# A change to a kernel

A Trainium2 kernel in raw Bass. Each change is traced through the code before it is run; then its result is given, and at the end why.

## The inputs

From the reference program:

~~~python
D_MODEL = 1024
BATCH = 1
SEQ = 256
DEPTH = 2
D_MIX = D_MODEL
MLSTM_HEADS = 4
MLSTM_DQK = D_MODEL // 8
MLSTM_DV = D_MODEL // 8
MLSTM_WIDTH = MLSTM_HEADS * MLSTM_DV
CONV_WIDTH = D_MIX - MLSTM_WIDTH
CONV_K = 3
CHUNK = 64
N_GROUPS = 4
EXPERTS_PER_GROUP = 4
TOP_K = 2
D_EXPERT = D_MODEL // 2
ALPHA = (2 * DEPTH) ** 0.25
BETA = (8 * DEPTH) ** -0.25
LN_EPS = 1e-5
IN_SIZES = (MLSTM_HEADS * MLSTM_DQK, MLSTM_HEADS * MLSTM_DQK, MLSTM_WIDTH, MLSTM_WIDTH,
            MLSTM_HEADS, MLSTM_HEADS, CONV_WIDTH, CONV_WIDTH, CONV_WIDTH)
D_IN = sum(IN_SIZES)
kernel_name = 'hybrid_mlstm_shortconv_hiermoe_deepnorm_adaln'
_drawn_inputs = setup_inputs
def setup_inputs(seed: int = 0) -> dict:
    key = jax.random.key(seed)
    ks = jax.random.split(key, 24)
    nrm = jax.random.normal
    H = MLSTM_HEADS
    G, E, F = N_GROUPS, EXPERTS_PER_GROUP, D_EXPERT
    x = nrm(ks[0], (BATCH, SEQ, D_MODEL), jnp.float32)
    c = nrm(ks[1], (BATCH, D_MODEL), jnp.float32)
    w_ada = nrm(ks[2], (DEPTH, D_MODEL, 6 * D_MODEL)) * (0.2 * D_MODEL ** -0.5)
    b_ada = 0.02 * nrm(ks[3], (DEPTH, 6 * D_MODEL))
    w_in = nrm(ks[4], (DEPTH, D_MODEL, D_IN)) * D_MODEL ** -0.5
    b_i = 0.1 * nrm(ks[5], (DEPTH, H))
    b_f = jnp.linspace(3.0, 6.0, H)[None, :] + 0.1 * nrm(ks[6], (DEPTH, H))
    b_gates = jnp.concatenate([b_i, b_f], axis=-1)
    mh_norm_w = 1.0 + 0.02 * nrm(ks[7], (DEPTH, MLSTM_WIDTH))
    w_conv = nrm(ks[8], (DEPTH, CONV_K, CONV_WIDTH)) * CONV_K ** -0.5
    w_out = nrm(ks[9], (DEPTH, D_MIX, D_MODEL)) * (BETA * D_MIX ** -0.5)
    ln1_g = 1.0 + 0.02 * nrm(ks[10], (DEPTH, D_MODEL))
    ln1_b = 0.02 * nrm(ks[11], (DEPTH, D_MODEL))
    w_grp = nrm(ks[12], (DEPTH, D_MODEL, G)) * D_MODEL ** -0.5
    b_grp = 0.01 * nrm(ks[13], (DEPTH, G))
    w_router = nrm(ks[14], (DEPTH, D_MODEL, G * E)) * D_MODEL ** -0.5
    b_router = 0.01 * nrm(ks[15], (DEPTH, G * E))
    w_gate = nrm(ks[16], (DEPTH, G, E, D_MODEL, F)) * D_MODEL ** -0.5
    w_up = nrm(ks[17], (DEPTH, G, E, D_MODEL, F)) * D_MODEL ** -0.5
    w_down = nrm(ks[18], (DEPTH, G, E, F, D_MODEL)) * (BETA * F ** -0.5)
    ln2_g = 1.0 + 0.02 * nrm(ks[19], (DEPTH, D_MODEL))
    ln2_b = 0.02 * nrm(ks[20], (DEPTH, D_MODEL))
    return {'x': x, 'c': c, 'w_ada': w_ada, 'b_ada': b_ada, 'w_in': w_in, 'b_gates': b_gates,
            'mh_norm_w': mh_norm_w, 'w_conv': w_conv, 'w_out': w_out, 'ln1_g': ln1_g,
            'ln1_b': ln1_b, 'w_grp': w_grp, 'b_grp': b_grp, 'w_router': w_router,
            'b_router': b_router, 'w_gate': w_gate, 'w_up': w_up, 'w_down': w_down,
            'ln2_g': ln2_g, 'ln2_b': ln2_b}
def setup_inputs(seed=0):
    import zlib
    import numpy as np
    out = dict(_drawn_inputs(seed))
    spreads = {}
    factors = {'mh_norm_w': 8.0, 'b_grp': 23.018, 'b_router': 20.486}
    for name, (base, spread) in spreads.items():
        noise = np.random.default_rng([zlib.crc32(name.encode()), seed]).standard_normal(out[name].shape)
        drawn = base * np.exp(spread * noise) if base else spread * noise
        out[name] = jnp.asarray(drawn.astype(out[name].dtype))
    for name, factor in factors.items():
        out[name] = (out[name] * factor).astype(out[name].dtype)
    return out
~~~

## The kernel

This version passes the check below. Parts that the changes do not touch are left out, as marked.

~~~python
from contextlib import ExitStack
import concourse.bass as bass
from concourse import mybir
ACT = mybir.ActivationFunctionType
ALU = mybir.AluOpType
AX = mybir.AxisListType
F32 = mybir.dt.float32
BF16 = mybir.dt.bfloat16
I32 = mybir.dt.int32
P = 128
HEADS = 4
EPS = 1e-5
CAP = 64
MASKED = -1e30
def trunk_kernel(nc, x, c, w_ada, b_ada, w_in, b_gates, mh_norm_w, w_conv, w_out, ln1_g, ln1_b,
                 w_grp, b_grp, w_router, b_router, w_gate, w_up, w_down, ln2_g, ln2_b, out):
    _, SEQ, D = x.shape
    DEPTH = w_in.shape[0]
    G, E, _, F = w_gate.shape[1:]
    T = SEQ // P
    KC = D // P
    FC = F // P
    DK = D // 8
    WM = HEADS * DK
    CH = WM // P
    EXPERTS = G * E
    PAIRS = EXPERTS // 2
    ROUNDS = SEQ // CAP
    NMOD = 6 * D // P
    ALPHA = float((2 * DEPTH) ** 0.25)
    SCALE = float(DK) ** -0.5
    assert T == 2 and DK == P and WM == 512 and 2 * CAP == P and CH == HEADS and F == 512
    RING = 6
    COLS = 512
    ADA_UNIT = [0, 1, 2, 3, 6, 7, 9, 10, 12, 13, 19, 20]
    PROJ_UNIT = [4, 5, 8, 11, 14, 15, 16]
    WOUT_UNIT = [17, 18]
    MOE = 21
    UNITS = MOE + 6 * PAIRS
    NBLK = 24
    COL_GATES = 4 * WM
    PROJ_COL = [0, WM, 2 * WM, 3 * WM, COL_GATES + 8 + WM, COL_GATES + 8 + 2 * WM, COL_GATES + 8]
    ADA_COL = [COLS * i for i in (0, 1, 2, 3, 6, 7, 4, 5, 8, 9, 10, 11)]
    GATE1, GATE2 = 6, 10
    WEIGHED = range(4, 12)
    ctx = ExitStack()
    with ctx:
        def sb(name, shape, dt=F32):
            return ctx.enter_context(nc.sbuf_tensor(name, shape, dt))
        def sem(name):
            return ctx.enter_context(nc.semaphore(name))
        bank = [ctx.enter_context(nc.psum_tensor(f"bank{i}", [P, COLS], F32)) for i in range(8)]
# ... lines 53 to 57 left out
        before = sb("before", [P, P])
# ... lines 59 to 67 left out
        zeros = sb("zeros", [P, COLS], BF16)
# ... lines 69 to 74 left out
        ln_g = sb("ln_g", [P, D])
        ln_b = sb("ln_b", [P, D])
        gate_row = sb("gate_row", [P, D])
# ... lines 78 to 81 left out
        X = sb("X", [P, T, D])
# ... lines 83 to 107 left out
        stats = sb("stats", [P, T, 2, 6])
        mv = sb("mv", [P, T, 2])
        var = sb("var", [P, 8])
        lnv = sb("lnv", [P, 8])
        rstd = sb("rstd", [P, 8])
# ... lines 113 to 130 left out
        both = sb("both", [P, T, E])
# ... lines 132 to 142 left out
        dn = kT[:, :, :].rearrange("p h s -> p (h s)")
# ... lines 144 to 147 left out
        x_landed = sem("x_landed")
        c_landed = sem("c_landed")
        cols_landed = sem("cols_landed")
        small_landed = [sem(f"small_landed{l}") for l in range(DEPTH)]
        route_landed = sem("route_landed")
        rows_landed = sem("rows_landed")
        consts = sem("consts")
        const_step = sem("const_step")
        dve_consts = sem("dve_consts")
        weighed = sem("weighed")
        cT_ready, cond_ready, cols_ready, cols_copied = sem("cT_ready"), sem("cond_ready"), sem("cols_ready"), sem("cols_copied")
        ada_sum, ada_part, ada_ext = sem("ada_sum"), sem("ada_part"), sem("ada_ext")
        mod_ready, gate_row_ready = sem("mod_ready"), sem("gate_row_ready")
        xT_ready, uT_act, uT_dve = sem("xT_ready"), sem("uT_act"), sem("uT_dve")
# ... lines 162 to 166 left out
        score_done, prob_ready, pv_done = sem("score_done"), sem("prob_ready"), sem("pv_done")
        hvar_ready, hrs_ready, h_ready, hT_done, hT_copied = sem("hvar_ready"), sem("hrs_ready"), sem("h_ready"), sem("hT_done"), sem("hT_copied")
        mix_done, var_ready, rs_ready, x_ready = sem("mix_done"), sem("var_ready"), sem("rs_ready"), sem("x_ready")
        logT_done, logT_copied, logit_done = sem("logT_done"), sem("logT_copied"), sem("logit_done")
        dif_ready, dexp_ready, mask_ready, pos_done = sem("dif_ready"), sem("dexp_ready"), sem("mask_ready"), sem("pos_done")
        pmax_ready, pmaxT_done, flag_ready = sem("pmax_ready"), sem("pmaxT_done"), sem("flag_ready")
        y_done = sem("y_done")
        dve_step, act_step = sem("dve_step"), sem("act_step")
        stored = sem("stored")
        class ExpertSems:
            def __init__(self, tag):
                self.disp = sem(f"disp_built{tag}")
                self.dispw = sem(f"dispw_built{tag}")
# ... lines 180 to 185 left out
                self.hh = sem(f"hidden_ready{tag}")
                self.hT = sem(f"hiddenT_done{tag}")
                self.hTc = sem(f"hiddenT_copied{tag}")
                self.cT = sem(f"combineT_done{tag}")
                self.cTc = sem(f"combineT_copied{tag}")
                self.down = sem(f"down_done{tag}")
                self.dn_act = sem(f"down_act{tag}")
                self.dn_dve = sem(f"down_dve{tag}")
                self.added = sem(f"pair_added{tag}")
        main = ExpertSems("")
        over = [ExpertSems(f"_over{l}") for l in range(DEPTH)]
        over_landed = [[sem(f"over_landed{l}_{j}") for j in range(6)] for l in range(DEPTH)]
        wg_all = w_gate.rearrange("l g e (i m p j) f -> p (l g e i) m (j f)", p=P, i=2, j=2)
        wu_all = w_up.rearrange("l g e (i m p j) f -> p (l g e i) m (j f)", p=P, i=2, j=2)
# ... lines 200 to 208 left out
        def slot(l, u):
            return (l * UNITS + u) % RING
        def arrived(eng, l, u, more=0):
            eng.wait_ge(landed[slot(l, u)], 16 * ((l * UNITS + u) // RING + 1) + 16 * more)
        def ada_turn(l, i):
            return 4 * l + i
        def weighed_sums(i):
            return part[:, i % 2, :] if i >= GATE2 else acc[:, i - 4, :]
        def blocks_before(u):
            return [4, 8, 10, 12, 16, 20, 24][u]
# ... lines 219 to 232 left out
        def expert_released(eng, n, j):
            if j < 4:
                eng.wait_ge((main.gate, main.up)[j // 2], 2 * n + j % 2 + 1)
            else:
                eng.wait_ge(main.down, 3 * n + 2 * (j % 2) + 1)
        def expert_dma(eng, l, p, j, s, signal):
            rows = 4 if j < 4 else 2
            first = (l * EXPERTS + 2 * p) * (rows // 2)
            both = slice(first, first + rows) if isinstance(first, int) else bass.ds(first, rows)
            src = (wg_all, wu_all, wd_all)[j // 2][:, both, j % 2, :]
            dst = ring[s][:, :, :].rearrange("p (e r) n -> p e (r n)", e=rows)
            eng.dma_start(dst, src).then_inc(signal, 16)
        def rows_of(c):
            o = c // 2 % 2 * COLS + c // 4 * SEQ
            return slice(o + c % 2, o + SEQ, 2)
        def load_gates(eng, l):
            eng.dma_start(b_gates_col[:, l:l + 1], b_gates[l].rearrange("(k a) -> k a", a=1)).then_inc(small_landed[l], 16)
            eng.dma_start(w_gates_sb[:, l, :, :], w_in[l].rearrange("(k p) n -> p k n", p=P)[:, :, COL_GATES:COL_GATES + 8]).then_inc(small_landed[l], 16)
        block = ctx.enter_context(nc.Block())
        @block.sync
        def _(sp):
            sp.dma_start(c_rows, c.rearrange("a (k p) -> (a k) p", p=P)).then_inc(c_landed, 16)
            for l in range(DEPTH):
                sp.dma_start(b_ada_rows[:, l, :], b_ada[l].rearrange("(k p) -> k p", p=P)).then_inc(cols_landed, 16)
                sp.dma_start(w_conv_rows[:, l, :], w_conv[l].rearrange("k (c p) -> (k c) p", p=P)).then_inc(cols_landed, 16)
                sp.dma_start(b_moe_rows[:, l, :], b_ada[l, 3 * D:5 * D].rearrange("(r n) -> r n", n=COLS)).then_inc(cols_landed, 16)
            for l in range(DEPTH):
                for u in range(MOE):
                    if l == 0 and u == PROJ_UNIT[0]:
                        for t in range(T):
                            sp.dma_start(X[:, t, :], x[0, t * P:(t + 1) * P, :]).then_inc(x_landed, 16)
                    if l * UNITS + u >= RING:
                        prev = (l, u - RING) if u >= RING else (l - 1, UNITS + u - RING)
                        released(sp, *prev)
                    sp.dma_start(ring[slot(l, u)][:, :, :], unit_source(l, u)).then_inc(landed[slot(l, u)], 16)
                for p in range(PAIRS):
                    for j in range(6):
                        released(sp, l, MOE + 6 * p + j - RING)
                        expert_dma(sp, l, p, j, slot(l, MOE + j), landed[slot(l, MOE + j)])
                sp.wait_ge(flag_ready, l + 1)
                more = sp.value_load(flag[0:1, l:l + 1])
                with sp.If(more != 0):
                    sp.wait_ge(main.down, 3 * PAIRS * (l + 1))
                    with sp.Fori(0, ROUNDS - 1) as r:
                        with sp.Fori(0, PAIRS) as p:
                            for j in range(6):
                                sp.wait_ge(over[l].down, 3 * (r * PAIRS + p))
                                expert_dma(sp, l, p, j, slot(l, MOE + j), over_landed[l][j])
                    sp.wait_ge(over[l].down, 3 * (ROUNDS - 1) * PAIRS)
            for t in range(T):
                sp.wait_ge(x_ready, 2 * T * (DEPTH - 1) + T + t + 1)
                sp.dma_start(out[0, t * P:(t + 1) * P, :], X[:, t, :]).then_inc(stored, 16)
            sp.wait_ge(stored, 16 * T)
        @block.gpsimd
        def _(pool):
            def select(t, pattern, base, cm, op, fill):
                return pool.affine_select(out=t, in_=t, compare_op=op, fill=fill, base=base,
                                          pattern=pattern, channel_multiplier=cm)
            def load_rows(l, which):
                g, b = ((ln1_g, ln1_b), (ln2_g, ln2_b))[which]
                gt = (2, 5)[which]
                pool.dma_start(gate_row[:, :], b_ada[l, gt * D:(gt + 1) * D].partition_broadcast(P)).then_inc(rows_landed, 16)
                pool.dma_start(ln_g[:, :], g[l].partition_broadcast(P)).then_inc(rows_landed, 16)
                pool.dma_start(ln_b[:, :], b[l].partition_broadcast(P)).then_inc(rows_landed, 16)
                if which == 0:
                    pool.dma_start(mh_w[:, :], mh_norm_w[l].partition_broadcast(P)).then_inc(rows_landed, 16)
            def load_route(i):
                pool.dma_start(b_route_row[:, i, 0:G], b_grp[i].partition_broadcast(P)).then_inc(route_landed, 16)
                pool.dma_start(b_route_row[:, i, G:G + EXPERTS], b_router[i].partition_broadcast(P)).then_inc(route_landed, 16)
                for c in range(0, KC, 2):
                    o = rows_of(c).start
# ... lines 304 to 351 left out
        def _(pe):
# ... lines 353 to 380 left out
            def ada_units(l, first, n):
                for i in range(first, first + n):
                    ada_unit(l, i)
                    if i > first:
                        ada_extract(l, i - 1)
                ada_extract(l, first + n - 1)
            def transpose_x(ready, value, step, cols):
                for t in range(T):
                    pe.wait_ge(ready, value + t * step)
                    for kc in range(KC):
                        o = (kc % 2) * SEQ + t * P
                        last = pe.transpose(bank[kc // 2][:, o:o + P], X[:, t, cols(kc)], ident[:, :])
                        if kc % 2 and t == T - 1:
                            last.then_inc(xT_ready, 1)
            def wait_block(l, b):
                if b >= 4:
                    if b - 4 < 16:
                        pe.wait_ge(proj_act, 16 * l + b - 3)
                    else:
                        pe.wait_ge(proj_dve, 8 * l + b - 19)
            def in_quarters(bk, weights, done):
                pe.matmul(bank[bk][:, 0:SEQ], zeros[:, 0:P], zeros[:, 0:SEQ], start=True, stop=False, skip_group_check=True)
                n = weights.shape[2]
                for kc in range(KC):
                    g = kc % 4
                    last = pe.matmul(bank[bk][32 * g:32 * g + n, 0:SEQ], weights[:, kc, :], uT[:, kc, :], start=False,
                                     stop=(kc >= 4), tile_position=(0, 32 * g), skip_group_check=True)
                last.then_inc(done, 1)
            def proj_block(l, u, b0, q):
                w = ring[slot(l, PROJ_UNIT[u])]
                wait_block(l, b0 + q)
                for kc in range(KC):
                    last = pe.matmul(bank[4 + (b0 + q) % 4][:, 0:SEQ], w[:, kc, q * P:(q + 1) * P],
                                     uT[:, kc, :], start=(kc == 0), stop=(kc == KC - 1))
                last.then_inc(proj_done, 1)
            def proj_channels(l, u, b0):
                arrived(pe, l, PROJ_UNIT[u])
                for q in range(4):
                    proj_block(l, u, b0, q)
# ... lines 420 to 425 left out
                        last = pe.matmul(bank[4 + (b0 + t) % 4][:, :], uT[:, kc, t * P:(t + 1) * P],
                                         w[:, kc, :], start=(kc == 0), stop=(kc == KC - 1))
                    last.then_inc(proj_done, 1)
            def gather(S, n, b):
                pe.wait_ge(S.disp, n + 1)
                if S is main and n % PAIRS:
                    pe.wait_ge(S.dn_act, n - 1)
                    pe.wait_ge(S.dn_dve, n - 1)
                for kc in range(KC):
                    for t in range(T):
                        last = pe.matmul(bank[6 + kc // 4][:, (kc % 4) * P:(kc % 4 + 1) * P],
                                         X[:, t, rows_of(kc)], disp[b][:, t, :],
                                         start=(t == 0), stop=(t == T - 1))
                    if kc % 4 == 3:
                        last.then_inc(S.gath, 1)
            def gate_up(bk, b, s, here, done):
                for h in range(2):
                    here(h)
                    for k in range(4):
                        for j in range(2):
                            last = pe.matmul(bank[bk][CAP * j:CAP * (j + 1), :], xg[b][:, 4 * h + k, CAP * j:CAP * (j + 1)],
                                             ring[s[h]][:, 4 * j + k, :], start=(h == 0 and k == 0),
                                             stop=(h == 1 and k == 3), tile_position=(0, CAP * j))
                    last.then_inc(done, 1)
            def hidden_T(S, n):
                pe.wait_ge(S.hh, n + 1)
                for f in range(FC):
                    last = pe.transpose(bank[6][:, f * P:(f + 1) * P], hh[:, f // 2 * SEQ + f % 2:(f // 2 + 1) * SEQ:2],
                                        ident[:, :])
                last.then_inc(S.hT, 1)
            def combine_T(S, n, b):
                pe.wait_ge(S.dispw, n + 1)
                for t in range(T):
                    last = pe.transpose(bank[7][:, t * P:(t + 1) * P], dispw[b][:, t, :], ident[:, :])
                last.then_inc(S.cT, 1)
            def down(S, n, s, here):
                def part_of(h, half):
                    for i in range(2):
                        f = 2 * h + i
                        for j in range(2):
                            last = pe.matmul(bank[6 + half][CAP * j:CAP * (j + 1), :], hhT[:, f, CAP * j:CAP * (j + 1)],
                                             ring[s[h]][:, 4 * j + 2 * i + half, :],
                                             start=(f == 0), stop=(f == FC - 1), tile_position=(0, CAP * j))
                    return last
                pe.wait_ge(S.hTc, n + 1)
                here(0)
                part_of(0, 0)
                pe.wait_ge(S.cTc, n + 1)
                part_of(0, 1).then_inc(S.down, 1)
                here(1)
                part_of(1, 0).then_inc(S.down, 1)
                part_of(1, 1).then_inc(S.down, 1)
            def combine(S, n, b, half):
                if half == 0:
                    pe.wait_ge(S.cTc, n + 1)
                pe.wait_ge((S.dn_act, S.dn_dve)[half], n + 1)
                for t in range(T):
                    last = pe.matmul(bank[2 * t + half][:, :], combT[b][:, t * P:(t + 1) * P],
                                     dn[:, half * COLS:(half + 1) * COLS], start=False, stop=False,
                                     skip_group_check=True)
                if half:
                    last.then_inc(S.added, 1)
            def pair(l, p):
                n, b = PAIRS * l + p, p % 2
                s = [slot(l, MOE + j) for j in range(6)]
                pe.wait_ge(main.xg_act, n + 1)
                pe.wait_ge(main.xg_dve, n + 1)
                gate_up(4, b, s[0:2], lambda i: arrived(pe, l, MOE + i, p), main.gate)
                if p + 1 < PAIRS:
                    gather(main, n + 1, 1 - b)
                if p == 0:
                    pe.wait_ge(flag_ready, l + 1)
                gate_up(5, b, s[2:4], lambda i: arrived(pe, l, MOE + 2 + i, p), main.up)
                if p:
                    combine(main, n - 1, 1 - b, 0)
                if p + 1 < PAIRS:
                    pe.wait_ge(main.xg_act, n + 2)
                    pe.wait_ge(main.xg_dve, n + 2)
                else:
                    pe.wait_ge(main.dn_dve, n)
                combine_T(main, n, b)
                hidden_T(main, n)
                if p:
                    combine(main, n - 1, 1 - b, 1)
                down(main, n, s[4:6], lambda i: arrived(pe, l, MOE + 4 + i, p))
            pe.wait_ge(consts, 1)
# ... lines 512 to 522 left out
            pe.wait_ge(cond_ready, 1)
            for l in range(DEPTH):
                ada_units(l, 0, 4)
                if l == 0:
                    transpose_x(x_landed, 16 * T, 0, lambda kc: slice(kc * P, (kc + 1) * P))
                else:
                    transpose_x(x_ready, 2 * T * l - T + 1, 1, lambda kc: slice(kc * P, (kc + 1) * P))
                pe.wait_ge(uT_act, 8 * l + 4)
                pe.wait_ge(uT_dve, 8 * l + 4)
                pe.wait_ge(small_landed[l], 16 * 2)
                in_quarters(3, w_gates_sb[:, l, :, :], gates_done)
                arrived(pe, l, PROJ_UNIT[0])
                proj_block(l, 0, 0, 0)
                pe.wait_ge(const_step, 28)
                pe.wait_ge(gates_copied, l + 1)
                pe.matmul(bank[3][0:8, SEQ:2 * SEQ], fold[:, 0:8], quarters[:, :], start=True, stop=True).then_inc(gates_ready, 1)
                for q in range(1, 4):
                    proj_block(l, 0, 0, q)
# ... lines 541 to 593 left out
                for i in (4, 5, 8, 9):
                    ada_extract(l, i)
                pe.wait_ge(x_ready, 2 * T * l + T)
                transpose_x(x_ready, 2 * T * l + 1, 1, rows_of)
                pe.wait_ge(uT_act, 8 * l + 8)
                pe.wait_ge(uT_dve, 8 * l + 8)
                pe.wait_ge(route_landed, 16 * 10 * DEPTH)
                in_quarters(6, w_route_sb[:, l, :, :], logT_done)
                for b in range(4):
                    pe.matmul(bank[b][:, :], zeros[:, 0:P], zeros[:, :], start=True, stop=False, skip_group_check=True)
                pe.wait_ge(logT_copied, l + 1)
                for t in range(T):
                    last = pe.matmul(bank[6][:, SEQ + 32 * t:SEQ + 32 * t + G + EXPERTS], quarters[:, t * P:(t + 1) * P],
                                     fold[:, :], start=True, stop=True)
                last.then_inc(logit_done, 1)
                pe.wait_ge(mask_ready, l + 1)
                pe.matmul(bank[6][:, 0:EXPERTS], before[:, :], mask[:, 0, :], start=True, stop=True)
                pe.matmul(bank[6][:, EXPERTS:2 * EXPERTS], ones[:, :], mask[:, 0, :], start=True, stop=False)
                pe.matmul(bank[6][:, EXPERTS:2 * EXPERTS], before[:, :], mask[:, 1, :],
                          start=False, stop=True).then_inc(pos_done, 1)
                ada_extract(l, GATE2)
                ada_extract(l, GATE2 + 1)
                gather(main, PAIRS * l, 0)
                pe.wait_ge(gate_row_ready, 4 * l + 4)
                pe.wait_ge(pmax_ready, l + 1)
                pe.transpose(bank[5][0:1, 0:P], pmax[:, :], ident[:, :]).then_inc(pmaxT_done, 1)
                for p in range(PAIRS):
                    pair(l, p)
                for half in range(2):
                    combine(main, PAIRS * (l + 1) - 1, (PAIRS - 1) % 2, half)
                more = pe.value_load(flag[0:1, l:l + 1])
                with pe.If(more != 0):
                    S = over[l]
                    s = [slot(l, MOE + j) for j in range(6)]
                    with pe.Fori(0, ROUNDS - 1) as r:
                        with pe.Fori(0, PAIRS) as p:
# ... lines 630 to 632 left out
                            pe.wait_ge(S.xg_dve, n + 1)
                            here = lambda j: pe.wait_ge(over_landed[l][j], 16 * n + 16)
                            gate_up(4, 0, s[0:2], lambda i: here(i), S.gate)
                            gate_up(5, 0, s[2:4], lambda i: here(2 + i), S.up)
                            hidden_T(S, n)
                            combine_T(S, n, 0)
                            down(S, n, s[4:6], lambda i: here(4 + i))
                            combine(S, n, 0, 0)
                            combine(S, n, 0, 1)
                pe.matmul(bank[0][:, :], zeros[:, 0:P], zeros[:, :], start=False, stop=True,
                          skip_group_check=True).then_inc(y_done, 1)
        @block.scalar
        def _(act):
            steps = [0]
            def link(ins):
                steps[0] += 1
                ins.then_inc(act_step, 1)
                act.wait_ge(act_step, steps[0])
            def ada_copies(l, first, n):
                for i in range(first, first + n):
                    act.wait_ge(ada_sum, ada_turn(l, i) + 1)
                    if 12 * l + i >= 2:
                        act.wait_ge(ada_ext, 12 * l + i - 1)
                    act.activation(part[:, i % 2, :], bank[4 + i % 2][:, :], ACT.Copy).then_inc(ada_part, 1)
            def modulate(l, which):
                for kc in (2, 3, 6, 7):
                    act.wait_ge(xT_ready, 8 * l + 4 * which + kc // 2 + 1)
                    act.activation(uT[:, kc, :], bank[kc // 2][:, (kc % 2) * SEQ:(kc % 2 + 1) * SEQ], ACT.Identity,
                                   bias=mod[:, 2 * which, kc:kc + 1], scale=mod[:, 2 * which + 1, kc:kc + 1]).then_inc(uT_act, 1)
            def rsqrt(first, n, ready, value, done):
                act.wait_ge(ready, value)
                link(act.activation(lnv[:, first:first + n], var[:, first:first + n], ACT.Ln))
                act.activation(rstd[:, first:first + n], lnv[:, first:first + n], ACT.Exp, scale=-0.5).then_inc(done, 1)
            def ln_rsqrt(l, which, t):
                rsqrt(t, 1, var_ready, T * (2 * l + which) + t + 1, rs_ready)
            def xg_half(S, n, b):
                act.wait_ge(S.gath, 2 * n + 1)
                for kc in range(4):
                    last = act.activation(xg[b][:, kc, :], bank[6][:, kc * P:(kc + 1) * P], ACT.Identity,
                                          bias=mod[:, 2, kc:kc + 1], scale=mod[:, 3, kc:kc + 1])
                last.then_inc(S.xg_act, 1)
            def silu(S, n):
                act.wait_ge(S.gate, 2 * n + 2)
                act.wait_ge(S.hh, n)
                act.activation(sg, bank[4][:, :], ACT.Silu).then_inc(S.sg, 1)
            def copies(S, n):
                act.wait_ge(S.hT, n + 1)
                act.activation(hb[:, 0, :], bank[6][:, :], ACT.Copy).then_inc(S.hTc, 1)
                act.wait_ge(S.down, 3 * n + 2)
                act.activation(dn[:, 0:COLS], bank[6][:, :], ACT.Copy).then_inc(S.dn_act, 1)
            load_gates(act, 0)
            act.wait_ge(cT_ready, 1)
            for kc in range(KC):
                last = act.activation(cond[:, kc, :], bank[6][:, 256 + kc:257 + kc].to_broadcast([P, 32]), ACT.Silu)
            last.then_inc(cond_ready, 1)
            act.preload_act_table_set("natural_log_exp_and_others")
            for l in range(DEPTH):
# ... lines 690 to 714 left out
                for q in range(CH):
                    act.wait_ge(proj_done, NBLK * l + 13 + q)
                    act.activation(ccT[:, q, :], bank[4 + q][:, 0:SEQ], ACT.Copy).then_inc(proj_act, 1)
                rsqrt(0, T * HEADS, hvar_ready, l + 1, hrs_ready)
                for b in range(2):
                    act.wait_ge(hT_done, 2 * l + b + 1)
                    act.activation(mixT[:, 2 * b:2 * b + 2, :], bank[4 + b][:, :].rearrange("p (h s) -> p h s", h=2),
                                   ACT.Copy).then_inc(hT_copied, 1)
                ln_rsqrt(l, 0, 0)
                ln_rsqrt(l, 0, 1)
                act.wait_ge(mod_ready, 2 * l + 2)
                modulate(l, 1)
                act.wait_ge(dif_ready, l + 1)
                act.activation(dexp[:, :, :], dif[:, :, :], ACT.Exp).then_inc(dexp_ready, 1)
                xg_half(main, PAIRS * l, 0)
                for p in range(PAIRS):
                    n = PAIRS * l + p
                    silu(main, n)
                    if p + 1 < PAIRS:
# ... lines 734 to 749 left out
        def _(dve):
            steps = [0]
            def link(ins):
                steps[0] += 1
                ins.then_inc(dve_step, 1)
                dve.wait_ge(dve_step, steps[0])
            def modulate(l, which):
                for kc in (0, 1, 4, 5):
                    dve.wait_ge(xT_ready, 8 * l + 4 * which + kc // 2 + 1)
                    dve.tensor_scalar(uT[:, kc, :], bank[kc // 2][:, (kc % 2) * SEQ:(kc % 2 + 1) * SEQ],
                                      mod[:, 2 * which + 1, kc:kc + 1], mod[:, 2 * which, kc:kc + 1],
                                      ALU.mult, ALU.add).then_inc(uT_dve, 1)
            def newton(first, n, ready, value):
                dve.wait_ge(ready, value)
                if n == 1:
                    link(dve.scalar_tensor_tensor(out=nt[:, first:first + 1], in0=rstd[:, first:first + 1], scalar=var[:, first:first + 1],
                                                  in1=rstd[:, first:first + 1], op0=ALU.mult, op1=ALU.mult))
                else:
                    link(dve.tensor_tensor(nt[:, first:first + n], rstd[:, first:first + n], rstd[:, first:first + n], ALU.mult))
                    link(dve.tensor_tensor(nt[:, first:first + n], nt[:, first:first + n], var[:, first:first + n], ALU.mult))
                link(dve.tensor_scalar(nt[:, first:first + n], nt[:, first:first + n], -0.5, 1.5, ALU.mult, ALU.add))
                link(dve.tensor_tensor(rstd[:, first:first + n], rstd[:, first:first + n], nt[:, first:first + n], ALU.mult))
            def ada_weigh(l, i):
# ... lines 773 to 775 left out
                for kc in range(1, KC):
                    ins = dve.scalar_tensor_tensor(out=sums, in0=w[:, kc, :], scalar=cond[:, kc, 0:1], in1=sums,
                                                   op0=ALU.mult, op1=ALU.add)
                    if kc < KC - 1:
                        link(ins)
                ins.then_inc(weighed, 1)
            def gate_rows(l, which):
                for half in range(2):
                    dve.wait_ge(ada_ext, 12 * l + (4, 10)[which] + half + 1)
                    cols = slice(half * COLS, (half + 1) * COLS)
                    if which == 0:
                        dve.scalar_tensor_tensor(out=gate_row[:, cols], in0=bank[4 + half][:, :], scalar=1.0,
                                                 in1=gate_row[:, cols], op0=ALU.add, op1=ALU.add).then_inc(gate_row_ready, 1)
                    else:
                        dve.tensor_scalar(gate2[:, cols], bank[4 + half][:, :], 1.0, None, ALU.add).then_inc(gate_row_ready, 1)
            def gate_row_2(l):
                dve.wait_ge(rows_landed, 16 * 7 * (l + 1))
                dve.wait_ge(gate_row_ready, 4 * l + 4)
                link(dve.tensor_tensor(gate_row[:, :], gate_row[:, :], gate2, ALU.add))
            def shift_scale(l):
                dve.wait_ge(ada_ext, 12 * l + 10)
                dve.tensor_tensor(mod[:, 2, :], bank[6][:, 2 * KC:3 * KC], b_ada_col[:, l, 3 * KC:4 * KC], ALU.add)
                dve.scalar_tensor_tensor(out=mod[:, 3, :], in0=bank[6][:, 4 * KC:5 * KC], scalar=1.0,
                                         in1=b_ada_col[:, l, 4 * KC:5 * KC], op0=ALU.add, op1=ALU.add).then_inc(mod_ready, 1)
            def residual_norm(l, which, between=None):
                def add(t, half):
                    if which == 0:
                        dve.wait_ge(mix_done, 4 * l + 2 * half + t + 1)
                    elif half == 0 and t == 0:
                        dve.wait_ge(y_done, l + 1)
                    cols = slice(half * COLS, (half + 1) * COLS)
                    link(dve.tensor_tensor(tmp[:, :], bank[2 * t + half][:, :], gate_row[:, cols], ALU.mult))
                    link(dve.scalar_tensor_tensor(out=X[:, t, cols], in0=X[:, t, cols], scalar=ALPHA,
                                                  in1=tmp[:, :], op0=ALU.mult, op1=ALU.add))
                    link(dve.bn_stats(stats[:, t, half, :], X[:, t, cols]))
                def moments(t):
                    link(dve.bn_aggr(mv[:, t, :], stats[:, t, :, :].rearrange("p a b -> p (a b)")))
                    dve.tensor_scalar(var[:, t:t + 1], mv[:, t, 1:2], EPS, None, ALU.add).then_inc(var_ready, 1)
                def centre(t):
                    link(dve.scalar_tensor_tensor(out=X[:, t, :], in0=X[:, t, :], scalar=mv[:, t, 0:1],
                                                  in1=ln_g[:, :], op0=ALU.subtract, op1=ALU.mult))
                def finish(t):
                    newton(t, 1, rs_ready, T * (2 * l + which) + t + 1)
                    dve.scalar_tensor_tensor(out=X[:, t, :], in0=X[:, t, :], scalar=rstd[:, t:t + 1],
                                             in1=ln_b[:, :], op0=ALU.mult, op1=ALU.add).then_inc(x_ready, 1)
                add(0, 0)
                if which == 0:
                    add(1, 0)
                add(0, 1)
                moments(0)
                centre(0)
                if which == 0:
                    finish(0)
                    add(1, 1)
                else:
                    add(1, 0)
                    finish(0)
                    add(1, 1)
                moments(1)
                centre(1)
                finish(1)
                if between:
                    between()
                    dve.wait_ge(mod_ready, 2 * l + 2)
            def first_of(value, biggest, chosen):
                link(dve.tensor_tensor(sc[:, :, :], value, biggest.to_broadcast([P, T, E]), ALU.is_equal))
                link(dve.tensor_tensor(sc[:, :, :], sc[:, :, :], prefer[:, :].unsqueeze(1).to_broadcast([P, T, E]), ALU.mult))
                link(dve.tensor_reduce(scm[:, :, :], sc[:, :, :], AX.X, ALU.max))
                link(dve.tensor_tensor(chosen, sc[:, :, :], scm[:, :, :].to_broadcast([P, T, E]), ALU.is_equal))
            def halves(e0):
                for j in range(2):
                    e = e0 + j
                    yield slice(CAP * j, CAP * (j + 1)), slice(e, e + 1) if isinstance(e, int) else bass.ds(e, 1)
            def build_disp(S, e0, b):
                for half, e in halves(e0):
                    for t in range(T):
                        last = dve.tensor_scalar(disp[b][:, t, half], slots[:, :], pos[:, t, e], None, ALU.is_equal)
                last.then_inc(S.disp, 1)
            def build_dispw(S, e0, b):
                for half, e in halves(e0):
                    for t in range(T):
                        last = dve.tensor_scalar(dispw[b][:, t, half], slots[:, :], pos[:, t, e], comb[:, t, e],
                                                 ALU.is_equal, ALU.mult)
                last.then_inc(S.dispw, 1)
            def build(S, e0, b):
                build_disp(S, e0, b)
                build_dispw(S, e0, b)
            def xg_half(S, n, b):
                dve.wait_ge(S.gath, 2 * n + 2)
                for kc in range(4, KC):
                    last = dve.tensor_scalar(xg[b][:, kc, :], bank[7][:, (kc - 4) * P:(kc - 3) * P], mod[:, 3, kc:kc + 1],
                                             mod[:, 2, kc:kc + 1], ALU.mult, ALU.add)
                last.then_inc(S.xg_dve, 1)
            def hidden(S, n):
                dve.wait_ge(S.sg, n + 1)
                dve.wait_ge(S.up, 2 * n + 2)
                dve.wait_ge(S.hT, n)
                dve.tensor_tensor(hh, sg, bank[5][:, :], ALU.mult).then_inc(S.hh, 1)
            def combine_copy(S, n, b):
                dve.wait_ge(S.cT, n + 1)
                dve.tensor_copy(combT[b], bank[7][:, 0:SEQ]).then_inc(S.cTc, 1)
            def down_copy(S, n):
                dve.wait_ge(S.down, 3 * n + 3)
                dve.tensor_copy(dn[:, COLS:2 * COLS], bank[7][:, :]).then_inc(S.dn_dve, 1)
            dve.memset(zeros[:, :], 0.0)
            dve.memset(v_ext[:, :, :, DK:DK + 1], 1.0)
            dve.memset(zT[:, :, 0:2], 0.0)
            for i in range(2):
                dve.memset(cums[i][:, 0:P], 0.0)
                last = dve.memset(maxs[i][:, 0:P], 0.0)
# ... lines 886 to 888 left out
            for l in range(DEPTH):
# ... lines 890 to 975 left out
                link(last)
                dve.tensor_scalar(var[:, :], mv_h[:, :, 1], EPS, None, ALU.add).then_inc(hvar_ready, 1)
                for q in range(CH):
                    dve.wait_ge(proj_done, NBLK * l + 17 + q)
# ... lines 980 to 982 left out
                for t in range(T):
                    for h in range(HEADS):
                        i = t * HEADS + h
                        last = dve.tensor_scalar(hb[:, t, h * DK:(h + 1) * DK], hb[:, t, h * DK:(h + 1) * DK],
                                                 mv_h[:, i, 0:1], rstd[:, i:i + 1], ALU.subtract, ALU.mult)
                link(last)
                dve.wait_ge(rows_landed, 16 * 7 * l + 16 * 4)
                link(dve.tensor_tensor(hb[:, :, :], hb[:, :, :], mh_w[:, :].unsqueeze(1).to_broadcast([P, T, WM]), ALU.mult))
                dve.tensor_tensor(hb[:, :, :], hb[:, :, :], o_sig[:, :, :], ALU.mult).then_inc(h_ready, 1)
                for q in range(CH):
                    tap = lambda k: w_conv_col[:, l, k * CH + q:k * CH + q + 1]
                    dve.wait_ge(proj_dve, 8 * l + q + 1)
                    link(dve.tensor_scalar(convT[:, :], zT[:, q, 0:SEQ], tap(0), None, ALU.mult))
# ... lines 996 to 1053 left out
                link(dve.tensor_reduce(pall[:, :], bank[5][0:1, 0:P], AX.X, ALU.max))
                dve.tensor_scalar(flag[:, l:l + 1], pall[:, :], float(CAP), None, ALU.is_ge).then_inc(flag_ready, 1)
                build(main, 2, 1)
                for p in range(PAIRS):
                    n, b = PAIRS * l + p, p % 2
                    if p + 1 < PAIRS:
                        xg_half(main, n + 1, 1 - b)
                    hidden(main, n)
                    combine_copy(main, n, b)
                    if p + 2 < PAIRS:
                        build(main, 2 * p + 4, b)
                    down_copy(main, n)
                    if p == 1:
                        gate_row_2(l)
                more = dve.value_load(flag[0:1, l:l + 1])
                with dve.If(more != 0):
                    S = over[l]
                    with dve.Fori(0, ROUNDS - 1) as r:
                        dve.wait_ge(S.disp, r * PAIRS)
                        dve.tensor_scalar(pos[:, :, :], pos[:, :, :], -float(CAP), None, ALU.add).then_inc(S.added, 1)
                        dve.wait_ge(S.added, (r + 1) * (PAIRS + 1) - PAIRS)
                        dve.memset(scm[:, :, :], 0.0)
# ... lines 1076 to 1078 left out
                            build(S, 2 * p, 0)
                            xg_half(S, n, 0)
                            hidden(S, n)
                            combine_copy(S, n, 0)
                            down_copy(S, n)
                        dve.wait_ge(S.added, (r + 1) * (PAIRS + 1))
                residual_norm(l, 1)
_INS = ['x', 'c', 'w_ada', 'b_ada', 'w_in', 'b_gates', 'mh_norm_w', 'w_conv', 'w_out', 'ln1_g', 'ln1_b',
        'w_grp', 'b_grp', 'w_router', 'b_router', 'w_gate', 'w_up', 'w_down', 'ln2_g', 'ln2_b']
def kernel(**inputs):
    import numpy as _np
    import concourse.bacc as _bacc
    from concourse import mybir as _mybir
    from concourse.bass_utils import run_bass_kernel_spmd as _run
    nc = _bacc.Bacc("TRN2", target_bir_lowering=False, num_devices=1)
    arrays, args = {}, []
    for name in _INS:
        a = _np.ascontiguousarray(inputs[name])
        arrays[f"in_{name}_dram"] = a
        args.append(nc.dram_tensor(f"in_{name}_dram", a.shape, _mybir.dt.from_np(a.dtype), kind="ExternalInput").ap())
    args.append(nc.dram_tensor("out_dram", arrays["in_x_dram"].shape, _mybir.dt.float32, kind="ExternalOutput").ap())
    trunk_kernel(nc, *args)
    r = _run(nc, [arrays], core_ids=[0])
    return r.results[0]["out_dram"]
~~~

## The check

Each version is built for the chip and then run in the instruction-level simulator with its race detector on. The run must end, and the outputs must be finite and agree with the reference within bounds. A version can fail by a data race, a semaphore race, a deadlock, NaN or inf, wrong values, a read of memory that it has not written, or a refusal by the build. The simulator fills memory that was never written with NaN and refuses most reads of bytes that still belong to an earlier tile.

## Change 1, to the kernel above

~~~diff
--- before.py
+++ after.py
@@ -151,6 +151,7 @@
         small_landed = [sem(f"small_landed{l}") for l in range(DEPTH)]
         route_landed = sem("route_landed")
         rows_landed = sem("rows_landed")
+        gate_landed = sem("gate_landed")
         consts = sem("consts")
         const_step = sem("const_step")
         dve_consts = sem("dve_consts")
@@ -170,7 +171,7 @@
         logT_done, logT_copied, logit_done = sem("logT_done"), sem("logT_copied"), sem("logit_done")
         dif_ready, dexp_ready, mask_ready, pos_done = sem("dif_ready"), sem("dexp_ready"), sem("mask_ready"), sem("pos_done")
         pmax_ready, pmaxT_done, flag_ready = sem("pmax_ready"), sem("pmaxT_done"), sem("flag_ready")
-        y_done = sem("y_done")
+        seeded, y_block = sem("seeded"), sem("y_block")
         dve_step, act_step = sem("dve_step"), sem("act_step")
         stored = sem("stored")
         class ExpertSems:
@@ -189,8 +190,8 @@
                 self.cT = sem(f"combineT_done{tag}")
                 self.cTc = sem(f"combineT_copied{tag}")
                 self.down = sem(f"down_done{tag}")
-                self.dn_act = sem(f"down_act{tag}")
-                self.dn_dve = sem(f"down_dve{tag}")
+                self.dn_left = sem(f"down_left{tag}")
+                self.dn_right = sem(f"down_right{tag}")
                 self.added = sem(f"pair_added{tag}")
         main = ExpertSems("")
         over = [ExpertSems(f"_over{l}") for l in range(DEPTH)]
@@ -291,7 +292,7 @@
             def load_rows(l, which):
                 g, b = ((ln1_g, ln1_b), (ln2_g, ln2_b))[which]
                 gt = (2, 5)[which]
-                pool.dma_start(gate_row[:, :], b_ada[l, gt * D:(gt + 1) * D].partition_broadcast(P)).then_inc(rows_landed, 16)
+                pool.dma_start(gate_row[:, :], b_ada[l, gt * D:(gt + 1) * D].partition_broadcast(P)).then_inc(gate_landed, 16)
                 pool.dma_start(ln_g[:, :], g[l].partition_broadcast(P)).then_inc(rows_landed, 16)
                 pool.dma_start(ln_b[:, :], b[l].partition_broadcast(P)).then_inc(rows_landed, 16)
                 if which == 0:
@@ -429,8 +430,8 @@
             def gather(S, n, b):
                 pe.wait_ge(S.disp, n + 1)
                 if S is main and n % PAIRS:
-                    pe.wait_ge(S.dn_act, n - 1)
-                    pe.wait_ge(S.dn_dve, n - 1)
+                    pe.wait_ge(S.dn_left, n - 1)
+                    pe.wait_ge(S.dn_right, n - 1)
                 for kc in range(KC):
                     for t in range(T):
                         last = pe.matmul(bank[6 + kc // 4][:, (kc % 4) * P:(kc % 4 + 1) * P],
@@ -475,15 +476,17 @@
                 here(1)
                 part_of(1, 0).then_inc(S.down, 1)
                 part_of(1, 1).then_inc(S.down, 1)
-            def combine(S, n, b, half):
+            def combine(S, n, b, half, last_pair=False):
                 if half == 0:
                     pe.wait_ge(S.cTc, n + 1)
-                pe.wait_ge((S.dn_act, S.dn_dve)[half], n + 1)
+                pe.wait_ge((S.dn_left, S.dn_right)[half], n + 1)
                 for t in range(T):
                     last = pe.matmul(bank[2 * t + half][:, :], combT[b][:, t * P:(t + 1) * P],
                                      dn[:, half * COLS:(half + 1) * COLS], start=False, stop=False,
                                      skip_group_check=True)
-                if half:
+                    if last_pair:
+                        last.then_inc(y_block, 1)
+                if half and not last_pair:
                     last.then_inc(S.added, 1)
             def pair(l, p):
                 n, b = PAIRS * l + p, p % 2
@@ -496,13 +499,15 @@
                 if p == 0:
                     pe.wait_ge(flag_ready, l + 1)
                 gate_up(5, b, s[2:4], lambda i: arrived(pe, l, MOE + 2 + i, p), main.up)
+                if p == 1:
+                    pe.wait_ge(seeded, l + 1)
                 if p:
                     combine(main, n - 1, 1 - b, 0)
                 if p + 1 < PAIRS:
                     pe.wait_ge(main.xg_act, n + 2)
                     pe.wait_ge(main.xg_dve, n + 2)
                 else:
-                    pe.wait_ge(main.dn_dve, n)
+                    pe.wait_ge(main.dn_right, n)
                 combine_T(main, n, b)
                 hidden_T(main, n)
                 if p:
@@ -599,8 +604,6 @@
                 pe.wait_ge(uT_dve, 8 * l + 8)
                 pe.wait_ge(route_landed, 16 * 10 * DEPTH)
                 in_quarters(6, w_route_sb[:, l, :, :], logT_done)
-                for b in range(4):
-                    pe.matmul(bank[b][:, :], zeros[:, 0:P], zeros[:, :], start=True, stop=False, skip_group_check=True)
                 pe.wait_ge(logT_copied, l + 1)
                 for t in range(T):
                     last = pe.matmul(bank[6][:, SEQ + 32 * t:SEQ + 32 * t + G + EXPERTS], quarters[:, t * P:(t + 1) * P],
@@ -620,7 +623,7 @@
                 for p in range(PAIRS):
                     pair(l, p)
                 for half in range(2):
-                    combine(main, PAIRS * (l + 1) - 1, (PAIRS - 1) % 2, half)
+                    combine(main, PAIRS * (l + 1) - 1, (PAIRS - 1) % 2, half, last_pair=True)
                 more = pe.value_load(flag[0:1, l:l + 1])
                 with pe.If(more != 0):
                     S = over[l]
@@ -639,8 +642,6 @@
                             down(S, n, s[4:6], lambda i: here(4 + i))
                             combine(S, n, 0, 0)
                             combine(S, n, 0, 1)
-                pe.matmul(bank[0][:, :], zeros[:, 0:P], zeros[:, :], start=False, stop=True,
-                          skip_group_check=True).then_inc(y_done, 1)
         @block.scalar
         def _(act):
             steps = [0]
@@ -678,8 +679,6 @@
             def copies(S, n):
                 act.wait_ge(S.hT, n + 1)
                 act.activation(hb[:, 0, :], bank[6][:, :], ACT.Copy).then_inc(S.hTc, 1)
-                act.wait_ge(S.down, 3 * n + 2)
-                act.activation(dn[:, 0:COLS], bank[6][:, :], ACT.Copy).then_inc(S.dn_act, 1)
             load_gates(act, 0)
             act.wait_ge(cT_ready, 1)
             for kc in range(KC):
@@ -724,6 +723,12 @@
                 ln_rsqrt(l, 0, 1)
                 act.wait_ge(mod_ready, 2 * l + 2)
                 modulate(l, 1)
+                act.wait_ge(uT_act, 8 * l + 8)
+                act.wait_ge(uT_dve, 8 * l + 8)
+                act.wait_ge(x_ready, 2 * T * l + T)
+                for b in range(4):
+                    last = act.activation(bank[b][:, :], X[:, b // 2, b % 2 * COLS:(b % 2 + 1) * COLS], ACT.Copy, scale=ALPHA)
+                last.then_inc(seeded, 1)
                 act.wait_ge(dif_ready, l + 1)
                 act.activation(dexp[:, :, :], dif[:, :, :], ACT.Exp).then_inc(dexp_ready, 1)
                 xg_half(main, PAIRS * l, 0)
@@ -789,9 +794,37 @@
                     else:
                         dve.tensor_scalar(gate2[:, cols], bank[4 + half][:, :], 1.0, None, ALU.add).then_inc(gate_row_ready, 1)
             def gate_row_2(l):
-                dve.wait_ge(rows_landed, 16 * 7 * (l + 1))
+                dve.wait_ge(gate_landed, 16 * 2 * (l + 1))
                 dve.wait_ge(gate_row_ready, 4 * l + 4)
                 link(dve.tensor_tensor(gate_row[:, :], gate_row[:, :], gate2, ALU.add))
+            def last_norm(l):
+                def counted(t, half):
+                    dve.wait_ge(y_block, 4 * l + 2 * half + t + 1)
+                    return dve.bn_stats(stats[:, t, half, :], bank[2 * t + half][:, :])
+                def moments(t, ins):
+                    link(ins)
+                    link(dve.bn_aggr(mv[:, t, :], stats[:, t, 0:2, :].rearrange("p a b -> p (a b)")))
+                    dve.tensor_scalar(var[:, t:t + 1], mv[:, t, 1:2], EPS, None, ALU.add).then_inc(var_ready, 1)
+                def centre(t):
+                    for half in range(2):
+                        cols = slice(half * COLS, (half + 1) * COLS)
+                        last = dve.scalar_tensor_tensor(out=X[:, t, cols], in0=bank[2 * t + half][:, :], scalar=mv[:, t, 0:1],
+                                                        in1=ln_g[:, cols], op0=ALU.subtract, op1=ALU.mult)
+                    return last
+                def finish(t):
+                    dve.scalar_tensor_tensor(out=X[:, t, :], in0=X[:, t, :], scalar=rstd[:, t:t + 1],
+                                             in1=ln_b[:, :], op0=ALU.mult, op1=ALU.add).then_inc(x_ready, 1)
+                counted(0, 0)
+                counted(1, 0)
+                moments(0, counted(0, 1))
+                moments(1, counted(1, 1))
+                dve.wait_ge(rows_landed, 16 * 5 * (l + 1))
+                link(centre(0))
+                newton(0, 1, rs_ready, T * (2 * l + 1) + 1)
+                finish(0)
+                link(centre(1))
+                newton(1, 1, rs_ready, T * (2 * l + 1) + 2)
+                finish(1)
             def shift_scale(l):
                 dve.wait_ge(ada_ext, 12 * l + 10)
                 dve.tensor_tensor(mod[:, 2, :], bank[6][:, 2 * KC:3 * KC], b_ada_col[:, l, 3 * KC:4 * KC], ALU.add)
@@ -875,8 +908,10 @@
                 dve.wait_ge(S.cT, n + 1)
                 dve.tensor_copy(combT[b], bank[7][:, 0:SEQ]).then_inc(S.cTc, 1)
             def down_copy(S, n):
+                dve.wait_ge(S.down, 3 * n + 2)
+                dve.tensor_tensor(dn[:, 0:COLS], bank[6][:, :], gate_row[:, 0:COLS], ALU.mult).then_inc(S.dn_left, 1)
                 dve.wait_ge(S.down, 3 * n + 3)
-                dve.tensor_copy(dn[:, COLS:2 * COLS], bank[7][:, :]).then_inc(S.dn_dve, 1)
+                dve.tensor_tensor(dn[:, COLS:2 * COLS], bank[7][:, :], gate_row[:, COLS:2 * COLS], ALU.mult).then_inc(S.dn_right, 1)
             dve.memset(zeros[:, :], 0.0)
             dve.memset(v_ext[:, :, :, DK:DK + 1], 1.0)
             dve.memset(zT[:, :, 0:2], 0.0)
@@ -986,7 +1021,8 @@
                         last = dve.tensor_scalar(hb[:, t, h * DK:(h + 1) * DK], hb[:, t, h * DK:(h + 1) * DK],
                                                  mv_h[:, i, 0:1], rstd[:, i:i + 1], ALU.subtract, ALU.mult)
                 link(last)
-                dve.wait_ge(rows_landed, 16 * 7 * l + 16 * 4)
+                dve.wait_ge(rows_landed, 16 * 5 * l + 16 * 3)
+                dve.wait_ge(gate_landed, 16 * (2 * l + 1))
                 link(dve.tensor_tensor(hb[:, :, :], hb[:, :, :], mh_w[:, :].unsqueeze(1).to_broadcast([P, T, WM]), ALU.mult))
                 dve.tensor_tensor(hb[:, :, :], hb[:, :, :], o_sig[:, :, :], ALU.mult).then_inc(h_ready, 1)
                 for q in range(CH):
@@ -1062,9 +1098,9 @@
                     combine_copy(main, n, b)
                     if p + 2 < PAIRS:
                         build(main, 2 * p + 4, b)
+                    if p == 0:
+                        gate_row_2(l)
                     down_copy(main, n)
-                    if p == 1:
-                        gate_row_2(l)
                 more = dve.value_load(flag[0:1, l:l + 1])
                 with dve.If(more != 0):
                     S = over[l]
@@ -1082,7 +1118,7 @@
                             combine_copy(S, n, 0)
                             down_copy(S, n)
                         dve.wait_ge(S.added, (r + 1) * (PAIRS + 1))
-                residual_norm(l, 1)
+                last_norm(l)
 _INS = ['x', 'c', 'w_ada', 'b_ada', 'w_in', 'b_gates', 'mh_norm_w', 'w_conv', 'w_out', 'ln1_g', 'ln1_b',
         'w_grp', 'b_grp', 'w_router', 'b_router', 'w_gate', 'w_up', 'w_down', 'ln2_g', 'ln2_b']
 def kernel(**inputs):
~~~

### Trace

1. The diff in order.
 - New semaphore `gate_landed`. `y_done` gives way to `seeded` and `y_block`. `dn_act`/`dn_dve` become `dn_left`/`dn_right`.
 - `load_rows`: the `gate_row` DMA now signals `gate_landed`.
 - `gather`: waits on the renamed semaphores.
 - `combine`: new `last_pair`, which increments `y_block` per matmul and skips `S.added`.
 - `pair`: waits for `seeded` at p == 1, and uses `dn_right` in the last pair.
 - PE: the four zeroing matmuls on banks 0-3 go, and so does the closing matmul with `y_done`.
 - ACT: the `dn` copy leaves `copies`, and four activations write ALPHA*X into banks 0-3.
 - DVE: `gate_row_2` waits on `gate_landed`. `last_norm` is new. `down_copy` multiplies both halves by `gate_row`. The row waits are recounted. `gate_row_2` moves to p == 0. `last_norm(l)` replaces `residual_norm(l, 1)`.

2. Row counts. `load_rows(l, 0)` gives `rows_landed` 3 DMAs and `load_rows(l, 1)` gives 2, so 5 per layer. `16 * 5 * l + 16 * 3` is 48 then 128. `16 * 5 * (l + 1)` is 80 then 160. `gate_landed` gets 2 per layer: waits of 16 and 48 for the first load, 32 and 64 for the second. These agree. The waits before each load are in left-out lines of the gpsimd block, so nothing more is claimed about them.

3. `dn_left` and `dn_right`. The DVE increments each once per pair. `gather(main, n + 1)` waits for n of both, so pair n-1 has left banks 6 and 7. `combine(n - 1, half 0)` waits `dn_left` >= n before `hidden_T(n)` reuses bank 6. In the last pair `dn_right` >= n precedes `combine_T` on bank 7. Does the DVE overwrite `dn` while `combine` still reads it? `down(n)` follows both halves of `combine(n - 1)` on PE, and matmuls complete in program order, so `S.down` at 3n+2 closes that.

4. `gate_row_2` at p == 0. It waits for the second `gate_row` load and `gate_row_ready` 4l+4, and its addition is linked before `down_copy` reads `gate_row`. Pair 0 therefore multiplies by the complete gate. Each product has one PSUM input, one SBUF input and fp32 output, which is legal for the DVE.

5. Ordering of the seed. ACT waits `uT_act` and `uT_dve` at 8l+8, so both engines have finished reading banks 0-3 after the transposes, and `x_ready` at 2Tl+T covers X. The bank map matches: b = 0,1 hold t = 0 and halves 0,1, while b = 2,3 hold t = 1. `combine` writes `bank[2 * t + half]`. The first `combine` runs at p == 1, after `seeded` >= l+1. There is no race and no cycle here.

6. Do the accumulating matmuls add to the seed? `combine` uses `start=False, stop=False`. The Trainium skill's PSUM page states that ScalarE writes neither set nor clear the written bits, and that a matmul without the start flag adds only where a bit is set and overwrites elsewhere. The removed matmuls with `start=True` over `bank[b][:, :]` used to set every column's bit; now the bits are whatever the last PE writes left.

7. Those last writes are `transpose_x(x_ready, 2 * T * l + 1, 1, rows_of)`. For bank 0 the trips are:
 - t=0, kc=0: columns 0-127
 - t=0, kc=1: columns 256-383
 - t=1, kc=0: columns 128-255
 - t=1, kc=1: columns 384-511

 Banks 1-3 follow the same order with kc = 2..7. X is fp32. These transposes must overwrite, because bank 0 already carries set bits from earlier use and the uT values have to come out right; so each behaves as a start. The same page says a start clears bits over the whole 2 KiB bank in the written quadrants, then sets only its own columns; an fp32 transpose does set its bits. All 128 partitions are written, hence all four quadrants. After the fourth trip only columns 384-511 have bits set.

8. Does anything restore the bits before the first `combine`? Printed PE work in between goes to bank 6 (`in_quarters(6, ...)`, the logits, the positions), banks 6 and 7 (`gather`, and pair 0's `combine_T`, `hidden_T` and `down`), and banks 4 and 5 (`gate_up`, the pmax transpose). `ada_extract` is left out; its printed readers use banks 4, 5 and 6. No printed PE write reaches banks 0-3.

 The first `combine` (n-1 = 0, half 0) then covers columns 0-511 of banks 0 and 2. Columns 0-383 are overwritten, losing ALPHA*X; columns 384-511 add to it. Half 1 does the same in banks 1 and 3. Later combines add to bits now set. With ALPHA = sqrt 2, three quarters of the residual path vanishes before `bn_stats`. The result is finite and far from the reference.

9. `last_norm` arithmetic. `y_block` 4l+2*half+t+1 follows PE's order: banks 0, 2, 1, 3. The statistics of both halves complete before the linked `bn_aggr`. `centre` subtracts the mean and multiplies by `ln_g`; `finish` applies `rstd` and `ln_b`. Since `ln_g` scales before `rstd`, the formula holds. In the overflow branch the DVE waits on `S.added`, which follows the extra combines, before reading statistics.

10. Bank reuse at the layer boundary. `finish(0)` raises `x_ready` to 3 in layer 0, and only then does `centre(1)` read banks 2 and 3. Layer 1's `transpose_x(x_ready, 3, 1, ...)` at t=0 needs just 3 and writes all four banks. Previously the last bank read (`add(1, 1)`) preceded `var_ready` for t=1, which could order PE through ACT's rsqrt and its later ada copies. Now `var_ready` for t=1 comes before `centre(1)`. The ACT tail and `ada_extract` are left out, so whether another edge orders this is not visible. A data race is therefore possible, though not established by the printed lines.

11. Weighing. The lost seed occurs on every schedule, in both layers, whatever the timing. The bank race at the layer boundary rests on unseen lines and could be reported earlier if real. Row counts, pair handshakes and operand legality hold. The forecast is wrong values from the seed being overwritten in columns 0-383 of each output bank, with the data race as the main alternative.

Verdict before the run: it gives wrong values (chance of passing: 7 in 100).

### Result

The version failed with a data race.

~~~text
PsumBankConflict: PSUM bank conflict (core 0): PE WRITE(bank2) and the earlier DVE READ(bank2) both use PSUM bank 2, partitions 0-31, and nothing orders them: the earlier instruction is DVE instruction #408 and engine PE is only synchronized with DVE instructions through #407.
Prior Instruction I-4563 : DVE TensorScalarPtr out=[dt.float32@X_set+1024:[[2048, 128], [1, 512]]] in=[dt.float32@bank2_set:[[512, 128], [1, 512]], dt.float32@mv_set+2:[[4, 128], [1, 1]], dt.float32@ln_g_set:[[1024, 128], [1, 512]]] op0=AluOpType.subtract reverse0=False op1=AluOpType.mult reverse1=False apply_transpose=False is_tensor_scalar_addr=False is_scalar_tensor_tensor=True is_tensor_tensor_scan=False negate_second_output=False 
Current Instruction I-1984 :  PE Matmult out=[dt.float32@bank2_set:[[512, 128], [1, 128]]] in=[dt.float32@ident_set:[[128, 128], [1, 128]], dt.float32@X_set+512:[[2048, 128], [1, 128]]] start_tensor_calc=True stop_tensor_calc=True is_transpose=True tile_size=(128, 128) tile_position=(0, 0) 
~~~

## Trying a fix

Step 10 found the reported fault: DVE #408 is `centre(1)`'s bank2 read; PE I-1984, a layer 1 transpose, is synchronized only through #407, `finish(0)`. Likely hidden behind it is steps 6 to 8's seed loss, cured by one bit-setting matmul per bank before `seeded`.

~~~diff
--- before.py
+++ after.py
@@ -604,4 +604,6 @@
                 pe.wait_ge(uT_dve, 8 * l + 8)
                 pe.wait_ge(route_landed, 16 * 10 * DEPTH)
+                for b in range(4):
+                    pe.matmul(bank[b][:, :], zeros[:, 0:P], zeros[:, :], start=True, stop=True, skip_group_check=True)
                 in_quarters(6, w_route_sb[:, l, :, :], logT_done)
                 pe.wait_ge(logT_copied, l + 1)
@@ -727,4 +729,5 @@
                 act.wait_ge(uT_dve, 8 * l + 8)
                 act.wait_ge(x_ready, 2 * T * l + T)
+                act.wait_ge(logT_done, l + 1)
                 for b in range(4):
                     last = act.activation(bank[b][:, :], X[:, b // 2, b % 2 * COLS:(b % 2 + 1) * COLS], ACT.Copy, scale=ALPHA)
@@ -822,6 +825,6 @@
                 link(centre(0))
                 newton(0, 1, rs_ready, T * (2 * l + 1) + 1)
+                link(centre(1))
                 finish(0)
-                link(centre(1))
                 newton(1, 1, rs_ready, T * (2 * l + 1) + 2)
                 finish(1)
~~~

`finish(0)` now raises `x_ready` only after the linked reads of banks 2 and 3. The matmuls set every written bit; `logT_done` follows them in PE order, so the seed lands later and `combine` adds to it. ACT's new wait closes no visible cycle, since `logT_done` needs only earlier ACT work. Left-out waits, especially those guarding the row reloads, remain the main risk, but passing is likely. Chance of passing: 84 in 100.

The patched version passed the check.

The run confirms that the reported conflict is gone, though the patched version was not run on a chip. The patch cures it by order. It gives up the overlap of `centre(1)` with the first transposes and restores the four matmuls that the change had removed; no run tested that hunk alone. A full wait in `transpose_x` would also do. "`logT_done` needs only earlier ACT work" is false: `uT_dve` and `route_landed` come before it too.

## Why change 1 failed

The deciding rule is that two engines on one PSUM bank and quadrant need an order; the message and the Trainium skill's PSUM page give it. Before the change `centre` read X. Bank 2's last read, in `add(1, 0)`, preceded `finish(0)`; bank 3's likely reached PE through ACT. On a chip, by that page, accesses that met would bring a collision error and wrong reads, or a bank overwritten first (not run).

The trace in hindsight. Step 10 found the right wait and the right reads but left them as "possible". Step 11 then ranked the lost seed first. It did say that a race could be reported earlier, but did not let that decide the ranking: a conflict stops the run in layer 1, before any output is compared.

Printed code allowed more. Before the transposes PE runs `ada_units(l, 0, 4)`; `WEIGHED = range(4, 12)` suggests those four units need no DVE weighing. The ACT copies wait on `ada_sum` and `ada_ext`. The norm's signal to ACT, `var_ready`, is raised for both t by `moments` before either `centre`, so the route through rsqrt cannot cover `centre(1)`.

Steps 6 to 8 describe a second fault that neither run reported. The message's `start_tensor_calc=True` on the transpose supports their reasoning. The patched version does not have it: four `start=True` matmuls are back, and ACT's seeding waits on `logT_done`, which follows them in PE order. The counts in steps 2, 3 and 9 hold.

To carry over. When a rewritten stage reads PSUM later than before, compare each bank's last read with the increments that the next writer of that bank waits for, directly or through another engine. At least one of them must come after that read.
